# A change to a kernel

A Trainium2 kernel in raw Bass. Each change is traced through the code before it is run; then its result is given, and at the end why.

## The inputs

From the reference program:

~~~python
D_MODEL = 1024
BATCH = 1
SEQ = 256
DEPTH = 2
N_META = 16
BLOCK = 128
N_A_LAYERS = DEPTH // 2
N_B_LAYERS = DEPTH - N_A_LAYERS
CONV_WIDTH = 31
N_HEADS = 8
HEAD_DIM = D_MODEL // (2 * N_HEADS)
V_DIM = 2 * HEAD_DIM
ROT_DIM = HEAD_DIM // 4
ROPE_THETA = 500000.0
PEER_HEADS = 8
PEER_KEYS = 128
PEER_EXPERTS = PEER_KEYS * PEER_KEYS
PEER_HALF = 128
PEER_QDIM = 2 * PEER_HALF
PEER_TOPK = 16
PEER_CHUNK = 128
EPS = 1e-6
N_MIXERS = 3
HEAD_DIM_2 = 64
N_HEADS_2 = D_MODEL // HEAD_DIM_2
D_FF = 4 * D_MODEL
ROPE_THETA_2 = 10000.0
NORM_EPS = 1e-6
NEG_INF = -1e30
NSA_KV_GROUPS = 4
NSA_CMP_LEN = 32
NSA_CMP_STRIDE = 16
NSA_CMP_HIDDEN = 4 * HEAD_DIM_2
NSA_SEL_LEN = 64
NSA_TOP_N = 16
NSA_WINDOW = 512
NSA_SEL_QBLOCK = 32
NSA_FORCE_BONUS = 1000.0
FOX_QBLOCK = 128
SWA_KV_HEADS = 2
SWA_WINDOW = 128
BAND_QBLOCK = 128
N_LAYERS_A = len(range(0, DEPTH, N_MIXERS))
N_LAYERS_B = len(range(1, DEPTH, N_MIXERS))
N_LAYERS_C = len(range(2, DEPTH, N_MIXERS))
def setup_inputs(seed=0):
    out = dict(first_inputs(seed))
    for name, value in second_inputs(seed + 1).items():
        if name != "x":
            out[name + "_2"] = value
    return out
def setup_inputs(seed=0):
    import zlib
    import numpy as np
    out = dict(_drawn_inputs(seed))
    spreads = {}
    factors = {'a_norm_g': 8.0,
     'a_pw1_b': 3.706,
     'a_ln_g': 5.103,
     'a_ln_b': 3.687,
     'kv_norm_g': 6.938,
     'b_norm_g': 8.0,
     'b_lambda_k2': 3.258,
     'b_subln_g': 7.771,
     'f_norm_g': 8.0,
     'f_wq': 3.143,
     'f_subkey1': 3.248,
     'f_subkey2': 3.227,
     'f_u': 3.524,
     'f_v': 3.118,
     'final_norm_g': 5.728}
    for name, (base, spread) in spreads.items():
        noise = np.random.default_rng([zlib.crc32(name.encode()), seed]).standard_normal(out[name].shape)
        drawn = base * np.exp(spread * noise) if base else spread * noise
        out[name] = jnp.asarray(drawn.astype(out[name].dtype))
    for name, factor in factors.items():
        out[name] = (out[name] * factor).astype(out[name].dtype)
    return out
~~~

## The kernel

This version passes the check below. Parts that the changes do not touch are left out, as marked.

~~~python
from contextlib import ExitStack
import numpy as np
import concourse.bass as bass
from concourse import mybir
F32 = mybir.dt.float32
F32R = mybir.dt.float32r
U32 = mybir.dt.uint32
I32 = mybir.dt.int32
ALU = mybir.AluOpType
ACT = mybir.ActivationFunctionType
AX_X = mybir.AxisListType.X
P = 128
D = 1024
NC = D // P
META = 16
SEQ = 256
T0 = META + SEQ
MOVED = SEQ - META
NT = SEQ // P
# ... lines 20 to 25 left out
NEG = -1e30
# ... lines 27 to 32 left out
NCMP = (SEQ - CMP_L) // CMP_STEP + 1
GROUPS = 4
SCALE = 0.125
# ... lines 36 to 41 left out
GATHERED = [dict(first=0, dot=5, gelu=24, add=27, every=1), dict(first=META + MOVED, dot=53, gelu=72, add=75, every=1),
            dict(first=META + MOVED, dot=5, gelu=40, add=44, every=2)]
# ... lines 44 to 47 left out
VEC = {}
_at = 0
for _name, _n in VEC_LIST:
    VEC[_name] = _at
    _at += NC * _n
# ... lines 53 to 59 stand in the diff
WARM_LOAD, WARM_SQUARES, WARM_ROOT, WARM_SCALE = 40, 9, 6, 14
WARM_DIFF, WARM_FILL = 20, 6
EXPS_BEFORE = {8: 0, 16: 1}
SECOND_FINISH, SECOND_EVERY, SECOND_TURN = 10, 3, 54
STAGES = [
# ... lines 65 to 110 left out
    for at, (kind, q) in enumerate(STAGES):
# ... lines 112 to 142 left out
def build_program(nc, dram, spill, meta_dram, out):
    stages = lay_out_stages()
    with ExitStack() as ctx:
# ... lines 146 to 149 left out
        def placed(name, shape, at, dt=F32):
# ... lines 151 to 179 left out
        arena_from = (nc.sbuf_base + 31) // 32 * 32
        arena = sb("arena", [P, ARENA])
        banks = ctx.enter_context(nc.psum_tensor("banks", [P, 8, 512], F32))
        cols = {}
        at = 0
# ... lines 185 to 187 left out
        ident, mean_w, iota = cols["ident"], cols["mean_w"], cols["iota"]
# ... lines 189 to 224 left out
        pv.at = max(pv.at, pq.at)
# ... lines 226 to 233 left out
        pv.at = P * KEYS
# ... lines 235 to 253 left out
        av.at = 2 * NC * SEQ + 2 * NC * T0
# ... lines 255 to 258 left out
        av.at = 4 * NC * SEQ + 32 * P + 2 * SEQ + P
# ... lines 260 to 276 left out
        at = cb_at
# ... lines 278 to 284 left out
        at = cc_at
# ... lines 286 to 288 left out
        pair_mask, cmp_mask, cmp_rows = set_c["pair_mask"], set_c["cmp_mask"], set_c["cmp_rows"]
# ... lines 290 to 295 left out
        cc.at = (cc.at + 7) // 8 * 8
        decay_at = cc.at
        kcT, vcT = cc(2, SEQ), cc(2, SEQ)
        fz = Carve(cc.at)(6, SEQ)
        fz_end = cc.at + 6 * SEQ
        gates = cc(NT, 48)
# ... lines 302 to 305 left out
        cc.at = max(cc.at, fz_end)
        rope_out = Carve(cc.at)(3, SEQ)
        pair_p = cc(4, 2 * SEQ)
        cc.at = (cc.at + 7) // 8 * 8
        blocks_at = cc.at
        blocks = [cc(16, GROUPS * NCMP) for _ in range(2)]
        cc.at = max(cc.at, blocks_at + 2 * 2 * 2 * SEQ)
# ... lines 313 to 316 left out
        def rounded(name, at, *dims):
            return nc.alloc_sbuf_tensor_at(name, [P, *dims], F32R, offset=arena_from + 4 * at)
        q_hi, q_lo = rounded("q_hi", 0, NC, SEQ), rounded("q_lo", NC * SEQ, NC, SEQ)
        k_hi, k_lo = rounded("k_hi", 2 * NC * SEQ, NC, SEQ), rounded("k_lo", 3 * NC * SEQ, NC, SEQ)
        dk_hi, dk_lo = rounded("dk_hi", 2 * NC * SEQ, NC, T0), rounded("dk_lo", 2 * NC * SEQ + NC * T0, NC, T0)
        tri_r = rounded("tri_r", tri_at, 3 * P)
# ... lines 323 to 329 stand in the diff
        vc_hi, vc_lo = rounded("vc_hi", cmp_at + 128, 2, 4, P), rounded("vc_lo", cmp_at + 128 + NC * P, 2, 4, P)
        blocks_hi = [rounded(f"blocks_hi{kv}", cmp_at + 128 + kv * 16 * GROUPS * NCMP, 16, GROUPS * NCMP) for kv in range(2)]
# ... lines 332 to 338 stand in the diff
        lam_sum, lam_exp, neg_lam = small[:, 2:4], small[:, 4:6], small[:, 6:7]
        row_max = small[:, 8:14].rearrange("p (a m) -> p a m", a=3)
        neg_max = small[:, 16:22].rearrange("p (a m) -> p a m", a=3)
        row_sum = small[:, 24:30].rearrange("p (a m) -> p a m", a=3)
        sub_ss, sub_root, sub_rstd = (small[:, 44 + 16 * i:60 + 16 * i] for i in range(3))
# ... lines 344 to 398 left out
        rope_hi, qk_hi, zeros_set, masks_rounded = sem("rope_hi"), sem("qk_hi"), sem("zeros_set"), sem("masks_rounded")
        v_hi_ready, decay_hi, decay_split = sem("v_hi_ready"), sem("decay_hi"), sem("decay_split")
        pair_scored, pair_max, pair_exp, pair_coef = (sem(n) for n in ("pair_scored", "pair_max", "pair_exp", "pair_coef"))
        pair_scaled, pair_scaled_pool, pair_turned = (sem(n) for n in ("pair_scaled", "pair_scaled_pool", "pair_turned"))
# ... lines 403 to 456 left out
        class Steps:
            def __init__(self, eng, sem_):
                self.eng, self.sem, self.n = eng, sem_, 0
            def mark(self, ins):
                ins.then_inc(self.sem, 1)
                self.n += 1
                return self.n
            def join(self, n=None):
                self.eng.wait_ge(self.sem, self.n if n is None else n)
            def link(self, ins):
                self.mark(ins)
                self.join()
# ... lines 469 to 486 left out
        def conv_tap(eng, steps, c, w):
# ... lines 488 to 495 left out
            elif w == 1:
                steps.mark(eng.tensor_scalar(o, src, tap, None, ALU.mult))
            else:
                steps.mark(eng.scalar_tensor_tensor(out=o, in0=src, scalar=tap, in1=o, op0=ALU.mult, op1=ALU.add))
            if w == CONV_W - 1:
                steps.join()
                eng.tensor_tensor(sums[0], sums[0], sums[1], ALU.add).then_inc(conv_kept, 1)
# ... lines 503 to 515 left out
        head_sel_ones = scan_ones.broadcast_to([16, SEQ])
# ... lines 517 to 520 left out
        def diff_rope_parts(g):
            return (dk_hi[:, g], dk_lo[:, g]) if g < NC else (q_hi[:, g - NC], q_lo[:, g - NC])
        NSA_SPLIT = [m for m in range(14) if m not in (8, 9)]
        def nsa_rope_parts(m):
            return (q_hi[:, m], q_lo[:, m]) if m < 8 else (k_hi[:, m - 10], k_lo[:, m - 10])
# ... lines 526 to 531 stand in the diff
                for pr in range(8):
                    for b in range(2):
                        units.append(dict(chunk=pr, b=b, k=pr, first=b == 0, last=b == 1, head=2 * pr + b,
                                          v=[(fox_v_hi[:, kt, pr, b], fox_v_lo[:, kt, pr, b]) for kt in range(2)]))
            else:
                for j in range(8):
                    pair = j // 4
                    for i in range(2):
                        for b in range(2):
                            units.append(dict(chunk=j, b=b, k=2 * i + pair, first=b + i == 0, last=b + i == 2,
                                              gate=3 * (4 * (2 * pair + b) + j % 4) + 1 + i,
                                              v=[(nsa_v_hi[:, kt, i, pair, b], nsa_v_lo[:, kt, i, pair, b]) for kt in range(2)]))
            return units
        def block_rows(eng, kv):
            src = (kcT, vcT)[kv]
            dst = blocks[kv].rearrange("p l (g c) -> p l g c", g=GROUPS)
            for g in range(GROUPS):
                rows = slice(64 * (g % 2), 64 * (g % 2) + 64)
                tokens = src[rows, g // 2].rearrange("p (c l f) -> p l f c", l=8, f=2)
                for par in range(2):
                    for half in range(2):
                        ins = eng.tensor_tensor(
                            dst[64 * par:64 * par + 64, 8 * half:8 * half + 8, g],
                            tokens[:, :, par, half:half + NCMP],
                            cmp_pos[rows, kv, par, 8 * half:8 * half + 8].unsqueeze(2).broadcast_to([64, 8, NCMP]), ALU.add)
# ... lines 557 to 563 left out
        def _(sp):
# ... lines 565 to 574 left out
            def dense_stream(s, first, second):
                n0, early = s["n0"], s["early"]
                f0, fused = n0 + early, s["n"] - early
                def chunk(n, i=None):
# ... lines 579 to 586 left out
                def load_in_loop(n, i):
                    sp.wait_ge(lo_ready, plus(2 * (n - CHUNK_SLOTS + 1), i, 16))
                    sp.dma_start(ring[:, slot_of(n), :], chunk(n, i)).then_inc(chunk_landed[slot_of(n)], 16)
# ... lines 590 to 659 left out
        def _(pe):
# ... lines 661 to 1013 left out
            def compress_out():
# ... lines 1015 to 1018 left out
                for pair in range(2):
                    for m in range(2):
                        mm = pe.matmul(banks[:, 5, pair * 64:(pair + 1) * 64], hid_wide[:, m, pair], cmp_w2[:, 1, m],
                                       start=m == 0, stop=m == 1, skip_group_check=True)
                mm.then_inc(cmp_out_summed, 1)
            def attend_pairs(s, units):
                p0, o0, fox = s["p0"], s["o0"], s["kind"] == "fox_attn"
                def cmp_scores():
                    pe.wait_ge(cmp_keys_split, 1)
                    for t in range(NT):
                        for j in range(8):
                            o = banks[:, 5, t * SEQ + j * 32:t * SEQ + (j + 1) * 32]
                            ts = slice(t * P, (t + 1) * P)
                            for n, (q, k) in enumerate(((q_hi, kc_hi), (q_lo, kc_hi), (q_hi, kc_lo))):
                                mm = pe.matmul(o, q[:, j, ts], k[:, j // 4], start=n == 0, stop=n == 2, skip_group_check=True)
                    mm.then_inc(cmp_scored, 1)
                def cmp_turn():
                    pe.wait_ge(cmp_weighed, 1)
                    for pair in range(2):
                        for t in range(NT):
                            at = t * SEQ + pair * P
                            mm = pe.transpose(banks[:, 5, pair * SEQ + t * P:pair * SEQ + (t + 1) * P], cmp_p[:, at:at + P], ident)
                    mm.then_inc(cmp_turned, 1)
                def scores(u):
                    both = units[u:u + 2]
                    if u >= 4:
# ... lines 1045 to 1061 stand in the diff
                def turn(u):
                    pe.wait_ge(pair_scaled, p0 + u + 1)
                    pe.wait_ge(pair_scaled_pool, p0 + u + 1)
                    if u >= 2:
                        pe.wait_ge(pair_lo, p0 + u - 1)
                    for n, at in enumerate((SEQ + P, 0, SEQ)):
                        mm = pe.transpose(banks[:, 2 + u % 2, n * P:(n + 1) * P], pair_p[:, u % 4, at:at + P], ident)
                    mm.then_inc(pair_turned, 1)
                def weigh(u):
                    un = units[u]
                    pe.wait_ge(pair_lo, p0 + u + 1)
                    if un["first"] and un["chunk"] >= 2:
                        pe.wait_ge(out_lo, o0 + un["chunk"] - 1)
                    o = banks[:, 4 + un["chunk"] % 2, 0:SEQ]
                    first = un["first"]
                    if not fox and un["last"]:
                        if u == 3:
                            pe.wait_ge(cmp_pT_ready, 1)
                        pair, r = un["chunk"] // 4, un["chunk"] % 4
                        for v, p in ((vc_hi, cmp_pT_hi), (vc_hi, cmp_pT_lo), (vc_lo, cmp_pT_hi)):
                            pe.matmul(o, v[:, pair, r], p[:, pair], start=False, stop=False, skip_group_check=True)
                    for kt, (vh, vl) in enumerate(un["v"]):
                        at = SEQ if kt == 0 else 0
                        ph, pl = (pair_pT[:, u % 2, i, at:at + SEQ] for i in range(2))
                        for n, (v, p) in enumerate(((vh, ph), (vh, pl), (vl, ph))):
                            mm = pe.matmul(o, v, p, start=first, stop=un["last"] and kt == 1 and n == 2, skip_group_check=True)
# ... lines 1088 to 1092 left out
                for u in range(len(units) + 4):
# ... lines 1094 to 1097 left out
                    if u == 0:
# ... lines 1099 to 1101 left out
                        pe.wait_ge(zeros_set, 3 if fox else 2)
# ... lines 1103 to 1110 left out
            def attend_diff(s):
                n_units = NT * HEADS
                def scores(u):
# ... lines 1114 to 1118 left out
                    for n, (q, k) in enumerate(((q_hi, dk_hi), (q_lo, dk_hi), (q_hi, dk_lo))):
                        for c in range(2):
                            o, rows = banks[:, 2 * (u % 2) + c, 0:T0], slice(64 * c, 64 * c + 64)
# ... lines 1122 to 1199 left out
        def _(act):
# ... lines 1201 to 1349 left out
                    act.wait_ge(tile_scores, stages[s["at"] + 1]["pt0"] + 1)
                    act.activation(dst, src, ACT.Copy, scale=rstd_col[:, 0:1]).then_inc(scores_stored, 1)
            def peer_select(s):
# ... lines 1353 to 1374 left out
                def exps(i):
                    act.wait_ge(tops_ready, s["pt0"] + i + 1)
                    ex = tile_tk[i]["ex"]
                    act.activation(ex, ex, ACT.Exp).then_inc(exps_ready, 1)
# ... lines 1379 to 1382 left out
                def copy_gathered_picks():
                    rows = slice(MOVED - P, MOVED - P + META)
                    for name, src in (("expert", pk["pickedi"].rearrange("p (h j) -> p h j", h=HEADS)), ("weight", pk["gate"])):
                        act.dma_start(meta_dram[name].rearrange("h t j -> t h j"), src[rows]).then_inc(gathered_picks_stored, 16)
# ... lines 1387 to 1516 left out
            def diff_lambda():
                act.wait_ge(lam_steps, 1)
                act.activation(lam_exp, lam_sum, ACT.Exp).then_inc(lam_steps, 1)
            def nsa_proj(s):
# ... lines 1521 to 1532 left out
                act.activation(ident_r[:, :], ident, ACT.Copy).then_inc(masks_rounded, 1)
# ... lines 1534 to 1540 left out
                act.wait_ge(zeros_set, 1)
# ... lines 1542 to 1547 left out
                act.activation(gates[:, :, :], banks[:, 4:6, 0:48], ACT.Sigmoid).then_inc(gates_ready, 1)
            def nsa_compress(s):
# ... lines 1550 to 1572 left out
                for b in range(2):
                    rows = slice(64 * b, 64 * b + 64)
                    src = banks[rows, 4, 0:n].rearrange("p (a b n) -> p a b n", a=2, b=2)[:, :, b]
                    ins = act.activation(kc_hi[rows, :, 16 * b:16 * b + NCMP], src, ACT.Copy)
# ... lines 1577 to 1581 left out
            def attend_pairs(s, units):
                p0, o0, fox = s["p0"], s["o0"], s["kind"] == "fox_attn"
                def cmp_exps():
                    act.wait_ge(cmp_shifted, 1)
                    act.activation(cmp_p, cmp_p, ACT.Exp, scale=SCALE).then_inc(cmp_exp, 1)
                def cmp_round():
                    act.wait_ge(cmp_turned, 1)
                    act.activation(cmp_pT_hi[:, :, :].rearrange("p a t -> p (a t)"), banks[:, 5, :], ACT.Copy)\
                        .then_inc(cmp_pT_hi_ready, 1)
                def exps(u):
                    act.wait_ge(pair_max, p0 + u + 1)
# ... lines 1593 to 1599 stand in the diff
                def round_turned(u):
                    act.wait_ge(pair_turned, p0 + u + 1)
                    if u >= 2:
                        act.wait_ge(pair_weighed, p0 + u - 1)
                    act.activation(pair_pT[:, u % 2, 0, P:2 * SEQ], banks[:, 2 + u % 2, 0:3 * P], ACT.Copy).then_inc(pair_hi, 1)
                def round_out(u):
                    c = units[u]["chunk"]
                    act.wait_ge(pair_weighed, p0 + u + 1)
                    act.activation(x_hi[:, c, META:T0], banks[:, 4 + c % 2, 0:SEQ], ACT.Copy).then_inc(out_hi, 1)
                for u in range(len(units) + 5):
                    if u == 4 and not fox:
                        cmp_round()
                    if 3 <= u < len(units) + 3:
                        round_turned(u - 3)
                    if u < len(units):
# ... lines 1615 to 1617 left out
                    if u >= 5 and units[u - 5]["last"]:
                        round_out(u - 5)
            def attend_diff(s):
# ... lines 1621 to 1630 left out
                def store(u):
                    full = len(diff_unit(u)[3]) * P
# ... lines 1633 to 1635 left out
                    act.activation(probsT[:, u % 2, 0:full], banks[:, 4 + u % 2, 0:full], ACT.Copy).then_inc(turned_stored, 1)
# ... lines 1637 to 1657 left out
            def fox_proj(s):
# ... lines 1659 to 1663 left out
                act.wait_ge(forget_parts, 1)
                steps.link(act.activation(fz[0:16, 1], fz[0:16, 0], ACT.Abs))
                steps.link(act.activation(fz[0:16, 1], fz[0:16, 1], ACT.Exp, scale=-1.0))
                act.activation(fz[0:16, 2], fz[0:16, 1], ACT.Ln, bias=1.0).then_inc(forget_abs, 1)
                for m in range(16, 24):
# ... lines 1669 to 1676 stand in the diff
                    for half in range(2):
                        src = banks[:, 2 * i + half, :].rearrange("p (r b d) -> p r b d", r=4, b=2)
                        for b in range(2):
                            ins = act.activation(fox_v_hi[:, i, 4 * half:4 * half + 4, b, 64 * b:64 * b + 64], src[:, :, b], ACT.Copy)
# ... lines 1681 to 1683 left out
            for s in stages:
# ... lines 1685 to 1695 left out
                elif kind == "q_proj":
                    one = diff_round(s, NC)
                    act.activation(tri_r[:, :], set_b["tri_wide"], ACT.Copy)
                    act.activation(ident_r[:, :], ident, ACT.Copy).then_inc(masks_rounded, 1)
# ... lines 1700 to 1713 left out
        def _(dve):
# ... lines 1715 to 1772 left out
            def norm_add(s):
                tk_ = tok_slice(SEQ)
                by = invert_roots(s["su0"], SEQ)
                for c in range(0, NC, 2):
# ... lines 1777 to 1780 left out
                    dve.tensor_tensor(h[:, c, tk_], h[:, c, tk_], mo[:, c], ALU.add).then_inc(h_final, 1)
            def conv_in(s):
                dve.wait_ge(taps_landed, 16)
                for p_ in range(8):
# ... lines 1785 to 1789 left out
                    dve.scalar_tensor_tensor(out=glu_u[:, p_, CONV_W - 1:], in0=banks[:, (2 * p_) % 4, 0:T0],
                                             scalar=vec("a_pw1_b", 0, p_), in1=glu_sig[:, p_ % 2],
                                             op0=ALU.add, op1=ALU.mult).then_inc(glu_done, 1)
                for c, w in dve_taps_beside(15):
                    conv_tap(dve, steps, c, w)
            def layernorm(s):
                dve.wait_ge(mean_summed, 1)
                steps.link(dve.tensor_copy(mean[:, :], banks[:, 6, 0:T0]))
                for c in range(NC):
                    dve.tensor_tensor(conv_y[:, c], conv_y[:, c], mean[:, :], ALU.subtract).then_inc(centred, 1)
# ... lines 1800 to 1802 left out
            def proj_add(s):
                tk_ = tok_slice(s["tokens"])
                for m in range(8):
# ... lines 1806 to 1808 left out
                    if s["bias"]:
                        ins = dve.scalar_tensor_tensor(out=dst, in0=src, scalar=vec("a_pw2_b", 0, m), in1=dst,
                                                       op0=ALU.add, op1=ALU.add)
                    else:
                        ins = dve.tensor_tensor(dst, src, dst, ALU.add)
# ... lines 1814 to 1830 left out
            def query_top16(j):
                tk, part = tile_tk[0], slice(4 * j, 4 * j + 4)
# ... lines 1833 to 1844 left out
            def peer_select(s):
                tiles, by_pool = peer_token_tiles(s["tokens"]), pool_groups(s)
                def tops(i):
# ... lines 1848 to 1874 left out
                    dve.tensor_tensor(tk["hit"], iota_cand.unsqueeze(1).broadcast_to([P, picks, NCAND]),
                                      flat.unsqueeze(2).broadcast_to([P, picks, NCAND]), ALU.is_equal).then_inc(compared, 1)
# ... lines 1877 to 1922 left out
                        dve.tensor_tensor(pk["gate"], tk["ex"], pk["inv"][:, 0:HEADS].unsqueeze(2).broadcast_to([P, HEADS, TOPK]),
                                          ALU.mult).then_inc(tile_picks, 1)
# ... lines 1925 to 1948 left out
            def dense(s):
# ... lines 1950 to 1958 left out
                def gathered_add(o, j):
# ... lines 1960 to 1966 left out
                    else:
                        dve.wait_ge(meta_row_used, meta_used(o, g))
                        ins = dve.scalar_tensor_tensor(out=meta_x[:, :], in0=meta_row[:, g % 2], scalar=coef[:, j:j + 1],
# ... lines 1970 to 1980 left out
                def gate(b, step):
# ... lines 1982 to 1984 left out
                def gated_rest(b):
                    dve.tensor_tensor(gated_lo[:, b, 0:tokens], act_gated[:, 0:tokens], gated_hi[:, b, 0:tokens].bitcast(F32),
                                      ALU.subtract).then_inc(gated_ready, 1)
# ... lines 1988 to 2061 left out
                if s["what"] == "peer":
                    for b in range(4):
# ... lines 2064 to 2066 left out
                        dve.tensor_tensor(dst, dst, src, ALU.add).then_inc(h_final, 2)
            def rope(s, m_count, tokens, dst, sin, beside=None, followed=0):
                for m in range(m_count):
# ... lines 2070 to 2076 left out
                    dve.tensor_tensor(dst(m), dst(m), rot[:, m % 2, 0:tokens], ALU.add).then_inc(rope_done, 1)
# ... lines 2078 to 2083 left out
                steps.link(dve.tensor_tensor(set_b["rope_sin"], set_b["rope_sin"], rstd[:, :], ALU.mult))
# ... lines 2085 to 2095 left out
            def q_proj(s):
                for j in range(2):
                    steps.link(dve.tensor_tensor(lam_tmp[:, j], lam_vecs[:, 2 * j], lam_vecs[:, 2 * j + 1], ALU.mult))
                dve.reduce_sum(lam_sum, lam_tmp, AX_X).then_inc(lam_steps, 1)
# ... lines 2100 to 2104 left out
            def nsa_proj(s):
# ... lines 2106 to 2119 left out
                for i in range(NT):
                    dve.wait_ge(v_hi_ready, i + 1)
                    src = banks[:, 2 + i, :].rearrange("p (k a b d) -> p k a b d", k=2, a=2, b=2)
                    for b in range(2):
                        cols = slice(64 * b, 64 * b + 64)
                        ins = dve.tensor_tensor(nsa_v_lo[:, i, :, :, b, cols], src[:, :, :, b],
                                                nsa_v_hi[:, i, :, :, b, cols].bitcast(F32), ALU.subtract)
                    ins.then_inc(nsa_v_split, 1)
            def nsa_compress(s):
# ... lines 2129 to 2135 left out
                for pair in range(2):
                    src = banks[:, 5, pair * 64:(pair + 1) * 64].unsqueeze(1).broadcast_to([P, 8, 64])
                    dve.tensor_tensor(work[:, pair * 512:(pair + 1) * 512].rearrange("p (a d) -> p a d", a=8), src,
                                      cmp_rows.unsqueeze(2).broadcast_to([P, 8, 64]), ALU.mult).then_inc(cmp_wide_ready, 1)
                dve.wait_ge(cmp_hi_ready, 1)
                for b in range(2):
                    rows, cols = slice(64 * b, 64 * b + 64), slice(16 * b, 16 * b + NCMP)
                    src = banks[rows, 4, 0:GROUPS * NCMP].rearrange("p (a b n) -> p a b n", a=2, b=2)[:, :, b]
                    ins = dve.tensor_tensor(kc_lo[rows, :, cols], src, kc_hi[rows, :, cols].bitcast(F32), ALU.subtract)
                ins.then_inc(cmp_keys_split, 1)
                for pair in range(2):
                    dve.wait_ge(cmp_hi_ready, pair + 2)
                    dve.tensor_tensor(vc_lo[:, pair].rearrange("p r c -> p (r c)"), work[:, pair * 512:(pair + 1) * 512],
                                      vc_hi[:, pair].rearrange("p r c -> p (r c)").bitcast(F32), ALU.subtract)
            def attend_pairs(s, units):
                p0, o0, fox = s["p0"], s["o0"], s["kind"] == "fox_attn"
                maps = [P, 32, 16]
                by_map = cmp_p.rearrange("p (m n) -> p m n", n=16)
                def cmp_shift():
                    dve.wait_ge(cmp_scored, 1)
                    for t in range(NT):
                        half = slice(t * SEQ, (t + 1) * SEQ)
                        mask = cmp_mask[:, t * 16:(t + 1) * 16].unsqueeze(1).broadcast_to([P, 16, 16])
                        steps.link(dve.tensor_tensor(cmp_p[:, half].rearrange("p (m n) -> p m n", n=16),
                                                     banks[:, 5, half].rearrange("p (m n) -> p m n", n=16), mask, ALU.add))
                    steps.link(dve.reduce_max(cmp_max, by_map, AX_X))
                    dve.tensor_tensor(by_map, by_map, cmp_max.unsqueeze(2).broadcast_to(maps), ALU.subtract)\
                       .then_inc(cmp_shifted, 1)
                def cmp_weigh():
                    dve.wait_ge(cmp_exp, 1)
                    steps.link(dve.reduce_sum(cmp_sum, by_map, AX_X))
                    steps.link(dve.reciprocal(cmp_coef, cmp_sum))
                    for t in range(NT):
                        at = cmp_coef[:, 16 * t:16 * t + 16].rearrange("p (a r b) -> p a r b", a=2, r=4)
                        gate = gates[:, t, :].rearrange("p (a b r f) -> p a r b f", a=2, b=2, r=4)[:, :, :, :, 0]
                        steps.link(dve.tensor_tensor(at, at, gate, ALU.mult))
                    dve.tensor_tensor(by_map, by_map, cmp_coef.unsqueeze(2).broadcast_to(maps), ALU.mult).then_inc(cmp_weighed, 1)
                def cmp_rest():
                    dve.wait_ge(cmp_pT_hi_ready, 1)
                    dve.tensor_tensor(cmp_pT_lo[:, :, :].rearrange("p a t -> p (a t)"), banks[:, 5, :],
# ... lines 2176 to 2196 stand in the diff
                                      pair_pT[:, u % 2, 0, P:2 * SEQ].bitcast(F32), ALU.subtract).then_inc(pair_lo, 1)
                def out_rest(u):
                    c = units[u]["chunk"]
                    dve.wait_ge(out_hi, o0 + c + 1)
# ... lines 2201 to 2210 stand in the diff
                        cmp_weigh()
                    if u == 4 and not fox:
                        cmp_rest()
                    if 3 <= u < len(units) + 3:
                        turned_rest(u - 3)
                    if u >= 5 and units[u - 5]["last"]:
                        out_rest(u - 5)
            def attend_diff(s):
                n_units = NT * HEADS
                def maxima(u):
                    nk = diff_unit(u)[2]
                    dve.wait_ge(scores_ready, u + 1)
                    steps.link(dve.reduce_max(row_max[:, u % 3], banks[:, 2 * (u % 2):2 * (u % 2) + 2, 0:nk], AX_X))
                    dve.tensor_scalar(neg_max[:, u % 3], row_max[:, u % 3], -SCALE, None, ALU.mult).then_inc(max_ready, 1)
                def mix(u):
                    nk = diff_unit(u)[2]
                    dve.wait_ge(exp_done, u + 1)
                    steps.link(dve.reciprocal(recips[:, u], row_sum[:, u % 3]))
# ... lines 2229 to 2231 left out
                    dve.scalar_tensor_tensor(out=first, in0=second, scalar=ratios[:, u:u + 1], in1=first,
                                             op0=ALU.mult, op1=ALU.add).then_inc(maps_mixed, 1)
# ... lines 2234 to 2246 left out
                steps.link(dve.reciprocal(sub_rstd, sub_root))
                dve.wait_ge(o_kept, n_units)
                for half in range(2):
                    for t in range(NT):
                        o = o_tok[:, t, half * 512:(half + 1) * 512].rearrange("p (h e) -> p h e", e=P)
                        at = t * HEADS + 4 * half
                        dve.tensor_tensor(o, o, sub_rstd[:, at:at + 4].unsqueeze(2).broadcast_to([P, 4, P]), ALU.mult)\
                           .then_inc(sub_scaled, 1)
                for b in range(4):
                    dve.wait_ge(out_hi, 2 * b + 2)
                    dve.scalar_tensor_tensor(out=x_lo[:, 2 * b:2 * b + 2, META:T0],
                                             in0=banks[:, b, :].rearrange("p (c t) -> p c t", c=2), scalar=subln_gain,
                                             in1=x_hi[:, 2 * b:2 * b + 2, META:T0].bitcast(F32),
                                             op0=ALU.mult, op1=ALU.subtract).then_inc(out_lo, 2)
            def fox_proj(s):
                for m in range(16):
# ... lines 2263 to 2265 left out
                    dve.tensor_tensor(lo, banks[:, m % 4, 0:SEQ], hi.bitcast(F32), ALU.subtract).then_inc(bank_free, 1)
                dve.wait_ge(forget_summed, 1)
                steps.link(dve.tensor_scalar(fz[0:16, 0], banks[0:16, 4, 0:SEQ], forget_b[0:16, 0:1], None, ALU.add))
                dve.tensor_scalar(fz[0:16, 3], fz[0:16, 0], 0.0, None, ALU.min).then_inc(forget_parts, 1)
                dve.wait_ge(forget_abs, 1)
                steps.link(dve.tensor_tensor(fz[0:16, 3], fz[0:16, 3], fz[0:16, 2], ALU.subtract))
                steps.link(dve.tensor_tensor_scan(fz[0:16, 2], head_sel_ones, fz[0:16, 3], 0.0, ALU.mult, ALU.add))
                dve.tensor_scalar(fz[0:16, 4], fz[0:16, 2], -1.0 / SCALE, None, ALU.mult).then_inc(decay_split, 1)
# ... lines 2274 to 2282 stand in the diff
                        src = banks[:, 2 * i + half, :].rearrange("p (r b d) -> p r b d", r=4, b=2)
                        for b in range(2):
                            at = (slice(None), i, slice(4 * half, 4 * half + 4), b, slice(64 * b, 64 * b + 64))
                            dve.tensor_tensor(fox_v_lo[at], src[:, :, b], fox_v_hi[at].bitcast(F32), ALU.subtract)
# ... lines 2287 to 2322 left out
        def _(pool):
# ... lines 2324 to 2358 left out
            def presum(s):
                tk_ = tok_slice(s.get("tokens", SEQ))
                for c in range(1, NC - 2):
                    pool.wait_ge(squares_ready, s["sq0"] + c + 1)
                    ins = pool.tensor_tensor(squares[:, 0, tk_], squares[:, 0, tk_], squares[:, c, tk_], ALU.add)
# ... lines 2364 to 2366 left out
            def norm_add(s):
                for j in range(NC // 2):
                    c = 2 * j + 1
                    pool.wait_ge(mo_scaled, s["hp0"] + j + 1)
                    pool.tensor_tensor(h[:, c, META:T0], h[:, c, META:T0], mo[:, c], ALU.add).then_inc(h_final_pool, 1)
            def sum_taps(list_):
                for c, w in list_:
# ... lines 2374 to 2380 left out
                    if w == CONV_W - 1:
                        steps.join()
                        pool.tensor_tensor(sums[0], sums[0], sums[1], ALU.add).then_inc(conv_kept, 1)
# ... lines 2384 to 2417 left out
            def peer_topk(s):
                tiles = peer_token_tiles(s["tokens"])
                def codes(i):
# ... lines 2421 to 2427 left out
                    for a, na, nb in CAND_ROWS:
                        o = tk["code"][:, :, at:at + na * nb].rearrange("p h (a b) -> p h a b", b=nb)
                        ins = pool.tensor_tensor(o, f[:, :, 0, a:a + na].unsqueeze(3).broadcast_to([P, nh, na, nb]),
# ... lines 2431 to 2433 left out
                def hits(i):
# ... lines 2435 to 2438 left out
                    for hd in range(HEADS):
                        code = tk["code"][:, hd].unsqueeze(1).broadcast_to([P, TOPK, NCAND])
                        ins = pool.tensor_tensor(hit4[:, hd], hit4[:, hd], code, ALU.mult)
# ... lines 2442 to 2462 left out
            def diff_rest(g):
                hi, lo = diff_rope_parts(g)
                pool.wait_ge(rope_hi, g + 1)
                pool.tensor_tensor(lo, diff_rope_dst(g), hi.bitcast(F32), ALU.subtract).then_inc(rope_lo, 1)
# ... lines 2467 to 2471 left out
            def nsa_rest(m):
                if m in NSA_SPLIT:
                    hi, lo = nsa_rope_parts(m)
                    pool.wait_ge(rope_hi, 2 * NC + NSA_SPLIT.index(m) + 1)
                    pool.tensor_tensor(lo, nsa_rope_dst(m), hi.bitcast(F32), ALU.subtract).then_inc(rope_lo, 1)
            def nsa_zeros():
                for v in (nsa_v_hi, nsa_v_lo):
                    pool.memset(v[:, :, :, :, :, :].rearrange("p k a b c d -> p (k a b c d)").bitcast(F32), 0.0)
                for k in (kc_hi, kc_lo):
                    pool.memset(k[:, :, :].bitcast(F32), 0.0)
# ... lines 2482 to 2489 stand in the diff
            def attend_pairs(s, units):
                for u in range(len(units)):
                    pool.wait_ge(pair_coef, s["p0"] + u + 1)
                    row = pair_p[:, u % 4, SEQ:2 * SEQ]
                    pool.tensor_scalar(row, row, pair_coef_[:, u % 4, 1:2], None, ALU.mult).then_inc(pair_scaled_pool, 1)
# ... lines 2495 to 2534 left out
                    steps.link(pool.tensor_tensor(set_b["rope_cos"], set_b["rope_cos"], rstd[:, :], ALU.mult))
# ... lines 2536 to 2559 left out
def rope_constants(rotated, half, theta, n_tokens, first=0):
    inv = np.float32(theta) ** (-np.arange(0, rotated, 2, dtype=np.float32) / np.float32(rotated))
    ang = np.arange(n_tokens, dtype=np.float32)[:, None] * inv.astype(np.float32)[None, :]
    cos = np.ones((P, n_tokens), np.float32)
    sin = np.zeros((P, n_tokens), np.float32)
    mat = np.zeros((P, P), np.float32)
# ... lines 2566 to 2572 left out
def shape_constants():
    q = np.arange(P)
    ident = np.eye(P, dtype=np.float32)
    iota = np.broadcast_to(np.arange(P, dtype=np.float32), (P, P))
    tri = np.where(q[None, :] <= q[:, None], 0.0, NEG).astype(np.float32)
    meta_sum = (q[:, None] % META == np.arange(META)[None, :]).astype(np.float32)
    a = np.concatenate([ident, np.full((P, P), 1.0 / D, np.float32), iota, meta_sum], axis=1)
    m, c, s = rope_constants(16, 8, 500000.0, T0)
    none = np.zeros((P, P), np.float32)
    b = np.concatenate([m, c, s, none, tri, none], axis=1)
    m, c, s = rope_constants(64, 32, 10000.0, SEQ)
# ... lines 2584 to 2590 stand in the diff
def kernel(**inputs):
    import concourse.bacc as _bacc
    from concourse.bass_utils import run_bass_kernel_spmd as _run
    g = {k: np.asarray(v) for k, v in inputs.items()}
    def by_chunk(w):
# ... lines 2596 to 2602 left out
    arrays["x"] = feature_major(np.concatenate([g["meta_tokens"], g["x"][0]], axis=0))
    arrays["vecs"] = np.concatenate([g[n].reshape(k * NC, P) for n, k in VEC_LIST], axis=0).T
    arrays["taps"] = g["a_dw_w"].reshape(CONV_W * NC, P).T
    arrays["const_a"], arrays["const_b"], arrays["const_c"] = shape_constants()
    arrays["subkeys"] = np.stack([g["f_subkey1"], g["f_subkey2"]], axis=1).reshape(4, KEYS, P).transpose(2, 0, 1)
    nsa, fox = g["nsa_w_in_2"][0], g["fox_w_in_2"][0]
    arrays["const_c"] = np.concatenate([
        arrays["const_c"], nsa[:, 2560:2608].reshape(NC, P, 48).transpose(1, 0, 2).reshape(P, -1),
        fox[:, 3072:3088].reshape(NC, P, 16).transpose(1, 0, 2).reshape(P, -1)], axis=1)
    arrays["forget_b"] = g["fox_b_f_2"].reshape(16, 1)
    lam = np.stack([g[f"b_lambda_{n}"][0] for n in ("q1", "k1", "q2", "k2")])
    arrays["lam_vecs"] = np.repeat(lam[None], P, axis=0)
# ... lines 2615 to 2617 left out
    arrays["cmp_w2d"] = np.concatenate([w2[0], w2[0]], axis=2).transpose(1, 0, 2)
# ... lines 2619 to 2664 left out
~~~

## The check

Each version is built for the chip and then run in the instruction-level simulator with its race detector on. The run must end, and the outputs must be finite and agree with the reference within bounds. A version can fail by a data race, a semaphore race, a deadlock, NaN or inf, wrong values, a read of memory that it has not written, or a refusal by the build. The simulator fills memory that was never written with NaN and refuses most reads of bytes that still belong to an earlier tile.

## Change 1, to the kernel above

~~~diff
--- before.py
+++ after.py
@@ -53,7 +53,7 @@
 NVEC = _at
 CONST_A = [("ident", P), ("mean_w", P), ("iota", P), ("meta_sum", META)]
 CONST_B = [("rope_mat", P), ("rope_cos", T0), ("rope_sin", T0), ("tri_wide", 3 * P)]
-CONST_C = [("rope_mat", P), ("rope_cos", SEQ), ("rope_sin", SEQ), ("pair_mask", 2 * SEQ), ("cmp_mask", NT * 16), ("row_ok", 2),
+CONST_C = [("rope_mat", P), ("rope_cos", SEQ), ("rope_sin", SEQ), ("pair_mask", SEQ), ("cmp_mask", NT * 16), ("row_ok", 2),
            ("cmp_rows", 8), ("gate_w", NC * 48), ("forget_w", NC * 16)]
 EARLY_FIRST, EARLY_BESIDE = 20, 12
 EARLY = (EARLY_FIRST + EARLY_BESIDE,) * 2
@@ -323,7 +323,7 @@
         v_at = 4 * NC * SEQ
         fox_v_hi, fox_v_lo = rounded("fox_v_hi", v_at, 2, 8, 2, P), rounded("fox_v_lo", cmp_at, 2, 8, 2, P)
         nsa_v_hi, nsa_v_lo = rounded("nsa_v_hi", v_at, 2, 2, 2, 2, P), rounded("nsa_v_lo", v_at + 16 * P, 2, 2, 2, 2, P)
-        mask_r = rounded("mask_r", v_at + 32 * P, 2 * SEQ)
+        mask_r = rounded("mask_r", v_at + 32 * P, SEQ)
         ident_r = rounded("ident_r", v_at + 32 * P + 2 * SEQ, P)
         pair_pT = rounded("pair_pT", blocks_at, 2, 2, 2 * SEQ)
         kc_hi, kc_lo = rounded("kc_hi", cmp_at, 2, 32), rounded("kc_lo", cmp_at + 64, 2, 32)
@@ -332,7 +332,8 @@
         blocks_lo = [rounded(f"blocks_lo{kv}", blocks_at + kv * 16 * GROUPS * NCMP, 16, GROUPS * NCMP) for kv in range(2)]
         cmp_pT_hi = rounded("cmp_pT_hi", cmp_at + 128 + 2 * NC * P, 2, SEQ)
         cmp_pT_lo = rounded("cmp_pT_lo", cmp_at + 128 + 2 * NC * P + 2 * SEQ, 2, SEQ)
-        decay = nc.alloc_sbuf_tensor_at("decay", [16, 2, 2 * SEQ], F32R, offset=arena_from + 4 * decay_at)
+        decay = nc.alloc_sbuf_tensor_at("decay", [P, SEQ + P], F32R, offset=arena_from + 4 * decay_at)
+        head_sel = nc.alloc_sbuf_tensor_at("head_sel", [P, 16], F32R, offset=arena_from + 4 * (decay_at + SEQ + P))
         pair_row_max, pair_neg_max, pair_row_sum, pair_coef_ = (att_small[:, i] for i in range(4))
         cmp_max, cmp_sum, cmp_coef = (cmp_small[:, i] for i in range(3))
         eps = small[:, 0:1]
@@ -526,6 +527,8 @@
         hid_tok = pair_p[0:GROUPS * NCMP, 3, :].rearrange("p (kv f) -> p kv f", kv=2)
         def score_bank(u):
             return (6, 7, 0, 1)[u % 4]
+        def score_cols(t):
+            return slice(0, SEQ) if t else slice(SEQ, SEQ + P)
         def pair_units(kind):
             units = []
             if kind == "fox_attn":
@@ -1045,17 +1048,16 @@
                         pe.wait_ge(pair_exp, p0 + u - 2)
                     for i, un in enumerate(both):
                         o = banks[:, score_bank(u + i), :]
-                        pe.matmul(o, ident_r[:, :], mask_r[:, :], start=True, stop=False, skip_group_check=True)
+                        pe.matmul(o[:, P:P + SEQ], ident_r[:, :], mask_r[:, :], start=True, stop=False, skip_group_check=True)
                         if fox:
-                            sel = ident_r[0:16, un["head"]:un["head"] + 1].broadcast_to([16, P])
-                            for part in range(2):
-                                pe.matmul(o, sel, decay[:, part], start=False, stop=False, skip_group_check=True)
+                            sel = head_sel[:, un["head"]:un["head"] + 1].broadcast_to([P, P])
+                            pe.matmul(o[:, 0:SEQ + P], sel, decay[:, :], start=False, stop=False, skip_group_check=True)
                     for t in range(NT):
                         ts = slice(t * P, (t + 1) * P)
                         for n, (q, k) in enumerate(((q_hi, k_hi), (q_lo, k_hi), (q_hi, k_lo))):
                             for i, un in enumerate(both):
                                 o, rows = banks[:, score_bank(u + i), :], slice(64 * un["b"], 64 * un["b"] + 64)
-                                mm = pe.matmul(o[:, t * SEQ:(t + 1) * SEQ], q[rows, un["chunk"], ts], k[rows, un["k"]],
+                                mm = pe.matmul(o[:, score_cols(t)], q[rows, un["chunk"], ts], k[rows, un["k"], 0:(t + 1) * P],
                                                start=False, stop=t == 1 and n == 2, skip_group_check=True)
                                 if t == 1 and n == 2:
                                     mm.then_inc(pair_scored, 1)
@@ -1593,7 +1595,7 @@
                     if u >= 4:
                         act.wait_ge(pair_turned, p0 + u - 3)
                     for t, n in enumerate((P, SEQ)):
-                        ins = act.activation(pair_p[:, u % 4, t * SEQ:t * SEQ + n], banks[:, score_bank(u), t * SEQ:t * SEQ + n], ACT.Exp,
+                        ins = act.activation(pair_p[:, u % 4, t * SEQ:t * SEQ + n], banks[:, score_bank(u), score_cols(t)], ACT.Exp,
                                              bias=pair_neg_max[:, u % 4, t:t + 1], scale=SCALE,
                                              accum_out=pair_row_sum[:, u % 4, t:t + 1])
                     ins.then_inc(pair_exp, 1)
@@ -1669,8 +1671,9 @@
                     follow(split_hi, act, s["n0"] + m)
                     if m == 18:
                         act.wait_ge(decay_split, 1)
-                        act.activation(decay[:, 0].rearrange("p (a t) -> p a t", a=2),
-                                       fz[0:16, 4].unsqueeze(1).broadcast_to([16, 2, SEQ]), ACT.Copy).then_inc(decay_hi, 1)
+                        act.wait_ge(zeros_set, 3)
+                        act.activation(decay[0:16, 0:SEQ], fz[0:16, 4], ACT.Copy)
+                        act.activation(decay[0:16, SEQ:SEQ + P], fz[0:16, 4, 0:P], ACT.Copy).then_inc(decay_hi, 1)
                 act.wait_ge(half_used, 2 * (s["n0"] + 24))
                 act.wait_ge(zeros_set, 3)
                 for i in range(NT):
@@ -2176,21 +2179,27 @@
                                       cmp_pT_hi[:, :, :].rearrange("p a t -> p (a t)").bitcast(F32), ALU.subtract)\
                        .then_inc(cmp_pT_ready, 1)
                 def maxima(u):
-                    dve.wait_ge(pair_scored, p0 + u + 1)
-                    steps.link(dve.reduce_max(pair_row_max[:, u % 4], banks[:, score_bank(u), :].rearrange("p (t k) -> p t k", t=2), AX_X))
-                    dve.tensor_scalar(pair_neg_max[:, u % 4], pair_row_max[:, u % 4], -SCALE, None, ALU.mult).then_inc(pair_max, 1)
+                    both = slice(u % 4, u % 4 + 2)
+                    dve.wait_ge(pair_scored, p0 + u + 2)
+                    for t in range(NT):
+                        steps.mark(dve.reduce_max(pair_row_max[:, both, t], banks[:, score_bank(u):score_bank(u) + 2, score_cols(t)], AX_X))
+                    steps.join()
+                    dve.tensor_scalar(pair_neg_max[:, both], pair_row_max[:, both], -SCALE, None, ALU.mult).then_inc(pair_max, 2)
                 def scale_rows(u):
-                    cf = pair_coef_[:, u % 4]
-                    dve.wait_ge(pair_exp, p0 + u + 1)
+                    both = slice(u % 4, u % 4 + 2)
+                    cf = pair_coef_[:, both]
+                    dve.wait_ge(pair_exp, p0 + u + 2)
                     if fox:
-                        dve.reciprocal(cf, pair_row_sum[:, u % 4]).then_inc(pair_coef, 1)
+                        dve.reciprocal(cf, pair_row_sum[:, both]).then_inc(pair_coef, 2)
                     else:
-                        steps.link(dve.reciprocal(cf, pair_row_sum[:, u % 4]))
+                        steps.link(dve.reciprocal(cf, pair_row_sum[:, both]))
                         n = units[u]["gate"]
-                        dve.tensor_tensor(cf, cf, gates[:, :, n], ALU.mult).then_inc(pair_coef, 1)
-                    dve.wait_ge(pair_coef, p0 + u + 1)
-                    dve.tensor_scalar(pair_p[:, u % 4, 0:P], pair_p[:, u % 4, 0:P], cf[:, 0:1], None, ALU.mult)\
-                       .then_inc(pair_scaled, 1)
+                        gate = gates[:, :, n:n + 13:12].rearrange("p t b -> p b t")
+                        dve.tensor_tensor(cf, cf, gate, ALU.mult).then_inc(pair_coef, 2)
+                    dve.wait_ge(pair_coef, p0 + u + 2)
+                    for i in range(2):
+                        dve.tensor_scalar(pair_p[:, u % 4 + i, 0:P], pair_p[:, u % 4 + i, 0:P], cf[:, i, 0:1], None, ALU.mult)\
+                           .then_inc(pair_scaled, 1)
                 def turned_rest(u):
                     dve.wait_ge(pair_hi, p0 + u + 1)
                     dve.tensor_tensor(pair_pT[:, u % 2, 1, P:2 * SEQ], banks[:, 2 + u % 2, 0:3 * P],
@@ -2201,10 +2210,10 @@
                     dve.tensor_tensor(x_lo[:, c, META:T0], banks[:, 4 + c % 2, 0:SEQ], x_hi[:, c, META:T0].bitcast(F32),
                                       ALU.subtract).then_inc(out_lo, 1)
                 for u in range(len(units) + 5):
-                    if u < len(units):
+                    if u < len(units) and u % 2 == 0:
                         maxima(u)
-                    if 1 <= u < len(units) + 1:
-                        scale_rows(u - 1)
+                    if 2 <= u < len(units) + 2 and u % 2 == 0:
+                        scale_rows(u - 2)
                     if u == 1 and not fox:
                         cmp_shift()
                     if u == 2 and not fox:
@@ -2274,9 +2283,9 @@
                 for m in range(16, 24):
                     follow(split_lo, dve, s["n0"] + m)
                 dve.wait_ge(decay_hi, 1)
-                dve.tensor_tensor(decay[:, 1].rearrange("p (a t) -> p a t", a=2),
-                                  fz[0:16, 4].unsqueeze(1).broadcast_to([16, 2, SEQ]),
-                                  decay[:, 0].rearrange("p (a t) -> p a t", a=2).bitcast(F32), ALU.subtract)
+                dve.tensor_tensor(head_sel[:, :], ident[:, 0:16], ident[:, 32:48], ALU.add)
+                dve.tensor_tensor(decay[32:48, 0:SEQ], fz[0:16, 4], decay[0:16, 0:SEQ].bitcast(F32), ALU.subtract)
+                dve.tensor_tensor(decay[32:48, SEQ:SEQ + P], fz[0:16, 4, 0:P], decay[0:16, SEQ:SEQ + P].bitcast(F32), ALU.subtract)
                 for i in range(NT):
                     for half in range(2):
                         dve.wait_ge(v_hi_ready, NT + 2 * i + half + 1)
@@ -2482,8 +2491,8 @@
                 pool.memset(hid_wide, 0.0).then_inc(zeros_set, 1)
             def fox_zeros():
                 for v in (fox_v_hi, fox_v_lo):
-                    ins = pool.memset(v[:, :, :, :, :].rearrange("p k r b d -> p (k r b d)").bitcast(F32), 0.0)
-                ins.then_inc(zeros_set, 1)
+                    pool.memset(v[:, :, :, :, :].rearrange("p k r b d -> p (k r b d)").bitcast(F32), 0.0)
+                pool.memset(decay[:, :].bitcast(F32), 0.0).then_inc(zeros_set, 1)
             def unseen_zeros():
                 pool.wait_ge(cmp_out_summed, 1)
                 pool.memset(pair_pT[:, :, :, 0:P].bitcast(F32), 0.0).then_inc(zeros_set, 1)
@@ -2584,7 +2593,7 @@
     ends = np.arange(16) * CMP_STEP + CMP_L - 1
     cmp_mask = np.concatenate([np.where(ends[None, :] <= (t * P + q)[:, None], 0.0, NEG) for t in range(NT)], axis=1)
     row_ok = np.repeat((q >= CMP_L - 1).astype(np.float32)[:, None], 2, axis=1)
-    pair_mask = np.concatenate([tri, np.full((P, P), NEG, np.float32), np.zeros((P, P), np.float32), tri], axis=1)
+    pair_mask = np.concatenate([tri, tri], axis=1)
     cmp_rows = (q[:, None] // 16 == np.arange(8)[None, :]).astype(np.float32)
     cc = np.concatenate([m, c, s, pair_mask, cmp_mask.astype(np.float32), row_ok, cmp_rows], axis=1)
     return tuple(np.ascontiguousarray(x, dtype=np.float32) for x in (a, b, cc))
~~~

### Trace

1. Inventory, in diff order.
 - CONST_C: `pair_mask` narrows from 512 to 256 words, so later cc carves shift down.
 - `mask_r`: 256 columns; `ident_r` stays put.
 - `decay`: [128, 384] at `decay_at`. New `head_sel`: [128, 16] just behind it.
 - New `score_cols(t)`: t=1 gives 0:256, t=0 gives 256:384.
 - PE `scores`: mask on 128:384, one decay matmul of K=128, causal key widths.
 - ACT `exps`: source columns. ACT `fox_proj`: extra `zeros_set` wait, two decay copies.
 - DVE `maxima` and `scale_rows`: two units per call, increments of 2.
 - DVE loop: even trips only, scaling at `u - 2`.
 - DVE `fox_proj`: builds `head_sel` and the low decay in partitions 32..47.
 - Pool `fox_zeros`: memset of `decay`, which now carries the increment.
 - Host mask: `[tri, tri]`.

2. Mask geometry. Query tile 1 lies in columns 0:256 with keys 0..255, so its diagonal block is 128:256. Tile 0 lies in 256:384 with keys 0..127, all diagonal. The mask on `o[:, P:P + SEQ]` puts tri on exactly those two blocks. Keys 0..127 of tile 1 need none.

3. Are columns 0:128 accumulated onto stale scores, since `start=True` names only 128:384? The Trainium skill's PSUM page says the first matmul clears the written bits of the whole 2 KiB bank in the quadrants written, and a later matmul without the flag overwrites where a bit is clear. All four quadrants are written. In fox the decay matmul over 0:384 overwrites 0:128 and adds elsewhere. In NSA the first t=1 product does so. The next two add. Nothing reads 384:512.

4. Key shapes: t=0 has `k[..., 0:128]` into 128 columns; t=1 has 256 into 256. `exps` copies 128 columns from 256:384 into `pair_p` 0:128, and 256 from 0:256 into 256:512. `turn` reads 384, 0 and 256, each 128 wide: all written.

5. Decay values. `head_sel` is `ident[:, 0:16] + ident[:, 32:48]`: column h has ones in rows h and 32+h. `decay` rows 0..15 hold the high part, rows 32..47 the remainder, so their sum is the previous two-part sum. Columns 0:256 serve tile 1 and 256:384 repeat keys 0..127 for tile 0. Do the other 96 rows hold NaN? `pool.memset(decay[:, :].bitcast(F32), 0.0)` covers all 128 partitions and 384 columns. `head_sel` is fully written by DVE.

6. Order around decay. Pool memset reaches `zeros_set` 3; ACT has `act.wait_ge(zeros_set, 3)` before its writes; DVE waits `decay_hi`, then writes rows 32..47. The chain closes. The two v memsets now carry no increment, but each Q7 core finishes its share of N before N+1, so completion of the last covers them. Does PE see `head_sel`? These writes precede the `fox_v_lo` writes in DVE's FIFO, where the former low decay write also stood without an increment. The PE wait on that stage is in lines left out.

7. Operand legality: the DVE subtraction reads two inputs at partition 0 and writes from partition 32. Inputs share a quadrant, so the two-quadrant hang does not arise. `head_sel` inputs both start at 0. The output is in SBUF. The stationary is a step-0 broadcast of one column, K=128 matching the moving operand.

8. What lived under `decay`? `decay_at` is the start of `kcT`, `vcT`, 1024 words; 400 are used, so `fz` behind is untouched. The new memset hits partitions 16..127 too. Could `kcT` still be read? The same function zeroes `fox_v_lo` at `cmp_at`, where `kc_hi` serves NSA scoring, so its call must follow NSA compression, which consumed `kcT`. The call site and its waits are left out.

9. Could ACT's earlier wait at m == 18 deadlock? It does so only if Pool's `fox_zeros` stands behind something fed by ACT's m ≥ 19 work. The call site is unseen; no printed line shows such a dependence.

10. `maxima(0)`: waits `pair_scored` p0+2, reads banks 6:8, writes slots 0,1. `maxima(2)`: banks 0:2, slots 2,3. `maxima(4)`: banks 6:8 again, having waited for `scores(4)`, which waits `pair_exp` p0+2, that is exps 0 and 1. So old `pair_neg_max` has been read. Input [128, 2, n] reduces to [128, 2]; both reductions are joined before the multiply.

11. `scale_rows(0)` at trip 2 waits `pair_exp` p0+2. `pair_row_sum` slot 0 is rewritten by exps(4), which needs `pair_max` from trip 4, after trip 2's reciprocal. Is `pair_coef_` slot 1 still in Pool's hands when `scale_rows(4)` rewrites it? That call needs exps(5), which waits `pair_turned` p0+2, thus turn(1), which waited `pair_scaled_pool` p0+2. Closed. Pool waiting p0+u+1 for u=0 is met by the increment of 2, after both coefficients.

12. NSA gate: units u and u+1 differ only in b, so gate indices differ by 12. `n:n + 13:12` picks n and n+12. Maximum n is 3·(8+3)+1+1 = 35, end 48, within 48. [P, t, b] is turned to [P, b, t], matching `cf`.

13. Deadlock in the pair pipeline. DVE trip u (even): maxima(u), scale(u-2), later turned_rest(u-3). `maxima(u)` needs scores u, u+1, which need exps(u-3). ACT reaches that after round_turned(u-6), whose turn needs scaling done by trip u-4. Fine. The danger is PE issuing turn(u-2) before scores(u): scaling u-2 now stands behind maxima(u). PE's calling lines are left out. ACT's `round_turned(u - 3)` and PE's range of `len(units) + 4` fit turn at u-3 and weigh at u-4. Then turn(u-2) comes in trip u+1 and turn(u-1) in trip u+2, both after scores(u) and also scaled.
 Middle, u=8: turned_rest(5) needs turn(5), scaled at DVE trip 6. Last, fox u=16: scale(14) covers 14 and 15, turned_rest(13) to (15) follow at trips 16 to 18. For NSA, trip 32 does the same.

14. Compression: trip 1 only runs `cmp_shift`; trip 2 runs maxima(2), scale(0), `cmp_weigh`. The first two need only scores and exps of early units, unless PE places its `cmp_turn` ahead of scores(2); `cmp_rest` stays at trip 4, before weigh(3) needs it.

15. PSUM collisions: DVE reads two score banks while ACT exps of those banks wait `pair_max`; PE writes the other pair. Different banks. The increment of 2 has the same form as `out_lo, 2`.

16. Host and layout: `pair_mask` is 256 wide in both CONST_C and the concatenation. The arena shrinks in use only: the cc carves behind `pair_mask` shift down.

17. Weighing: no printed line shows a fault. The remaining risks are the unseen PE trip order (a hang) and the unseen `fox_zeros` call (a hang or race). The riskiest new access is the K=128 read of `decay` rows outside 0..15 and 32..47, closed by the Pool memset and `act.wait_ge(zeros_set, 3)`. The forecast is a pass.

Verdict before the run: it passes the check (chance of passing: 82 in 100).

### Result

The version passed the check. It also gave the right result on a Trainium2 chip.

## Why change 1 passed

A near version failed with a data race:

~~~text
PsumBankConflict: PSUM bank conflict (core 0): PE WRITE(banks) and the earlier PE WRITE(banks) both use PSUM bank 7, partitions 0-31, and nothing orders them: the earlier instruction is PE instruction #18104 and engine PE is only synchronized with PE instructions through #18100. PSUM collision: two Tensor Engine matmuls from different row tiles (stationary operands at SBUF partitions 0 and 64, tiling mode 64x128) write the same PSUM bank quadrant (partitions 0-127 and 0-127) without ordering. The PE array runs different row tiles of one tiling mode concurrently; on trn2 this is NRT error 1004 (PSUM_COLLISION) at 4 or more fp32 columns per matmul and silently wrong sums at 1-2 columns.
[cut]
~~~

From that version to this one:

~~~diff
--- before.py
+++ after.py
@@ -333,6 +333,6 @@
         cmp_pT_hi = rounded("cmp_pT_hi", cmp_at + 128 + 2 * NC * P, 2, SEQ)
         cmp_pT_lo = rounded("cmp_pT_lo", cmp_at + 128 + 2 * NC * P + 2 * SEQ, 2, SEQ)
-        decay = nc.alloc_sbuf_tensor_at("decay", [48, SEQ + P], F32R, offset=arena_from + 4 * decay_at)
-        head_sel = nc.alloc_sbuf_tensor_at("head_sel", [48, 16], F32R, offset=arena_from + 4 * (decay_at + SEQ + P))
+        decay = nc.alloc_sbuf_tensor_at("decay", [P, SEQ + P], F32R, offset=arena_from + 4 * decay_at)
+        head_sel = nc.alloc_sbuf_tensor_at("head_sel", [P, 16], F32R, offset=arena_from + 4 * (decay_at + SEQ + P))
         pair_row_max, pair_neg_max, pair_row_sum, pair_coef_ = (att_small[:, i] for i in range(4))
         cmp_max, cmp_sum, cmp_coef = (cmp_small[:, i] for i in range(3))
@@ -1051,5 +1051,5 @@
                         pe.matmul(o[:, P:P + SEQ], ident_r[:, :], mask_r[:, :], start=True, stop=False, skip_group_check=True)
                         if fox:
-                            sel = head_sel[:, un["head"]:un["head"] + 1].broadcast_to([48, P])
+                            sel = head_sel[:, un["head"]:un["head"] + 1].broadcast_to([P, P])
                             pe.matmul(o[:, 0:SEQ + P], sel, decay[:, :], start=False, stop=False, skip_group_check=True)
                     for t in range(NT):
@@ -2284,5 +2284,5 @@
                     follow(split_lo, dve, s["n0"] + m)
                 dve.wait_ge(decay_hi, 1)
-                dve.tensor_tensor(head_sel[:, :], ident[0:48, 0:16], ident[0:48, 32:48], ALU.add)
+                dve.tensor_tensor(head_sel[:, :], ident[:, 0:16], ident[:, 32:48], ALU.add)
                 dve.tensor_tensor(decay[32:48, 0:SEQ], fz[0:16, 4], decay[0:16, 0:SEQ].bitcast(F32), ALU.subtract)
                 dve.tensor_tensor(decay[32:48, SEQ:SEQ + P], fz[0:16, 4, 0:P], decay[0:16, SEQ:SEQ + P].bitcast(F32), ALU.subtract)
~~~

The place most easily broken is the new decay matmul: its stationary operand starts at partition 0, and it writes the same bank as the score products that follow. For `un["b"] == 1` those products read `q[rows, ...]` with rows 64:128. `broadcast_to([P, P])`, with `decay` and `head_sel` at `[P, ...]`, makes the contraction 128 rows, so the matmul fills every row of the array and is no 64-row tile.

The near version used 48 rows. The message reports stationary operands at partitions 0 and 64, tiling mode 64x128, both writing bank 7, which is `score_bank(1)`. The earlier write is likely unit 1's decay matmul and the later one its first score product. The mask matmul also starts at partition 0, but has 128 rows.

The deciding rule is in the message: different row tiles of one tiling mode run concurrently. The Trainium skill's PSUM page likewise reports error 1004 for such a pair. The kernel before the change used a 16-row `sel`. By inference that fits a 32-row tile, another mode than the scores' 64; no message states this.

The wider contraction is harmless, because `pool.memset(decay[:, :].bitcast(F32), 0.0)` makes the unused rows zero and ACT waits `zeros_set` 3 before writing its own.

The trace in hindsight. The forecast was right, but the reasons miss the main risk. Step 5 (finite rows) and step 7 ("K=128 matching the moving operand") show the wide matmul to be sound in value and shape. Neither asks which row tile it occupies. Step 15 checks DVE, ACT and PE against each other, never PE against PE. Step 17 picks the right matmul for its row contents, not for its height.

Step 16's "The arena shrinks" holds for its use only: `arena` is `[P, ARENA]`, and the change does not touch `ARENA`.

Steps 6, 8, 9, 13 and 14 rested partly on left-out lines: PE's trip order, the PE wait after the split, and the `fox_zeros` call. The pass settles those doubts for the simulator run; the chip run gave the right result.

To carry over. When a matmul with a new contraction height joins an accumulation in a PSUM bank, work out its row tile and tiling mode, and compare them with those of neighbouring matmuls into that bank that start at other SBUF partitions.
